# A change to a kernel

A Trainium2 kernel in Tile. Each change is traced through the code before it is run; then its result is given, and at the end why.

## The reference

~~~python
import numpy as np
def setup_inputs():
    batch, heads, seq, dim = (8, 12, 1024, 64)
    return {'Q': np.random.randn(batch, heads, seq, dim).astype(np.float32), 'K': np.random.randn(batch, heads, seq, dim).astype(np.float32), 'V': np.random.randn(batch, heads, seq, dim).astype(np.float32), 'stride': 64}
def reference(Q: np.ndarray, K: np.ndarray, V: np.ndarray, stride: int) -> np.ndarray:
    batch, heads, seq, dim = Q.shape
    scale = 1.0 / np.sqrt(dim)
    result = np.zeros_like(V)
    for i in range(seq):
        attend_positions = np.arange(0, seq, stride)
        q = Q[:, :, i:i + 1, :].copy()
        k = K[:, :, attend_positions, :].copy()
        v = V[:, :, attend_positions, :].copy()
        scores = np.einsum('bhqd,bhkd->bhqk', q, k) * scale
        weights = np.exp(scores - np.max(scores, axis=-1, keepdims=True))
        weights = weights / (np.sum(weights, axis=-1, keepdims=True) + 1e-10)
        result[:, :, i, :] = np.einsum('bhqk,bhkd->bhqd', weights, v)[:, :, 0, :]
    return result.astype(np.float32)
import numpy as _np_drawn
_drawn = setup_inputs
def setup_inputs():
    _np_drawn.random.seed(228257001)
    return _drawn()
~~~

## The kernel

This version passes the check below.

~~~python
import dataclasses
import math
from contextlib import ExitStack
import concourse.bass as bass
import concourse.tile as tile
from concourse import bass_utils, mybir
from concourse._compat import with_exitstack
FP32 = mybir.dt.float32
BF16 = mybir.dt.bfloat16
I16 = mybir.dt.int16
I32 = mybir.dt.int32
AF = mybir.ActivationFunctionType
ALU = mybir.AluOpType
def _ap_with(ap: bass.AP, new_ap, extra_offset: int = 0) -> bass.AP:
    return dataclasses.replace(
        ap, ap=[list(p) for p in new_ap], offset=ap.offset + extra_offset
    )
def _copy(nc, out: bass.AP, in_: bass.AP):
    sides = [
        mybir.BassSymbolicTensorAccessPattern(
            ap=side.ap, dtype=side.dtype, bass_ap=side,
            is_dma=True, for_custom_bir_dma=True,
        )
        for side in (in_, out)
    ]
    return nc.sync.add_instruction(
        mybir.InstDMACopy(
            name=nc.get_next_instruction_name(), engine=mybir.EngineType.SP,
            ins=sides[:1], outs=sides[1:], queue="qSPDynamicHW",
            mode="Copy",
        )
    )
class Program:
    ENGINES = ("PE", "DVE", "ACT", "POOL", "SP")
    def __init__(self, nc, tc):
        self.nc, self.tc, self.ops = nc, tc, []
        self.writer, self.readers = {}, {}
    def op(self, engine, fn, reads=(), writes=(), after=(), lane=None, gate=None, gates=()):
        i = len(self.ops)
        deps, own = set(after), set()
        for k in reads:
            deps.add(self.writer.get(k))
            own.add(self.writer.get(k))
        for k in writes:
            deps.update(self.readers.get(k, ()))
            deps.add(self.writer.get(k))
            own.add(self.writer.get(k))
        deps.discard(None)
        for k in reads:
            self.readers.setdefault(k, []).append(i)
        for k in writes:
            self.writer[k], self.readers[k] = i, []
        self.ops.append(dict(
            engine=engine, fn=fn, lane=lane or engine, deps=deps, own=own,
            gate=gate, gates=gates,
        ))
        return i
    def plan(self):
        known = {e: {} for e in self.ENGINES}
        before = {e: {} for e in self.ENGINES}
        signals = set()
        carriers = {}
        for i, o in enumerate(self.ops):
            if o["gate"]:
                carriers.setdefault(o["gate"], []).append(i)
        def learn(e, d):
            for k, v in self.ops[d]["done"].items():
                known[e][k] = max(known[e].get(k, -1), v)
        for i, o in enumerate(self.ops):
            e, waits = o["engine"], []
            if e == "PE":
                for gate, n in o["gates"]:
                    assert carriers[gate][n - 1] < i, (i, gate, n)
                    learn(e, carriers[gate][n - 1])
            for d in sorted(o["deps"], reverse=True):
                p = self.ops[d]
                if p["lane"] == e and (e == "PE" or d not in o["own"]):
                    continue
                if known[e].get(p["lane"], -1) >= d:
                    continue
                assert e != "PE", ("PE needs more gates", i, d, p["lane"])
                while self.ops[d]["gate"]:
                    assert any(self.ops[j]["lane"] == p["lane"] for j in range(d + 1, i)), (i, o, d, p)
                    d = next(j for j in range(d + 1, i) if self.ops[j]["lane"] == p["lane"])
                waits.append(d)
                learn(e, d)
            o["waits"] = waits
            signals.update(waits)
            done = dict(known[e])
            if o["lane"] == e:
                for k, v in before[e].items():
                    done[k] = max(done.get(k, -1), v)
                before[e] = done
            done[o["lane"]] = i
            o["done"] = done
        counts = {}
        for i, o in enumerate(self.ops):
            transfer = o["lane"] != o["engine"]
            o["step"] = 16 if transfer else int(i in signals or o["engine"] == "PE")
            if o["gate"]:
                assert not transfer and i not in signals
                o["step"] = 0
            if o["step"]:
                counts[o["lane"]] = counts.get(o["lane"], 0) + o["step"]
            o["count"] = counts.get(o["lane"], 0)
        return counts, list(carriers)
    def emit(self, pe):
        nc = self.nc
        engines = {
            "PE": nc.tensor, "DVE": nc.vector, "ACT": nc.scalar,
            "POOL": nc.gpsimd, "SP": nc.sync,
        }
        counts, names = self.plan()
        sems = {lane: self.tc.alloc_semaphore(f"at_{lane}") for lane in counts}
        gates = {name: self.tc.alloc_semaphore(f"gate_{name}") for name in names}
        with self.tc.tile_critical(no_gpsimd_drain=True):
            for o in self.ops:
                if o["engine"] == "PE":
                    continue
                for d in o["waits"]:
                    p = self.ops[d]
                    engines[o["engine"]].wait_ge(sems[p["lane"]], p["count"])
                r = o["fn"]()
                if o["gate"]:
                    r.then_inc(gates[o["gate"]], 1)
                elif o["step"]:
                    r.then_inc(sems[o["lane"]], o["step"])
            for lane, n in counts.items():
                if lane.startswith("out"):
                    nc.sync.wait_ge(sems[lane], n)
            pe(sems["PE"], gates)
@with_exitstack
def kernel_body(
    ctx: ExitStack,
    tc: tile.TileContext,
    Q: bass.AP,
    K: bass.AP,
    V: bass.AP,
    stride: int,
    out: bass.AP,
):
    nc = tc.nc
    B, H, S, D = Q.shape
    NK = S // stride
    scale = 1.0 / math.sqrt(D)
    P = 128
    HG = 4
    NG = B * H // HG
    NC = NG // 2
    SD = S * D
    KW = P + NK
    TURN = 4
    assert B * H == NG * HG and S == 1024 and D == 64 and NK == 16 and NG % TURN == 0
    QBUFS = 10
    OBUFS = 8
    sb = ctx.enter_context(tc.tile_pool(name="sb", bufs=1))
    ps = ctx.enter_context(tc.tile_pool(name="ps", bufs=1, space=bass.MemoryType.PSUM))
    edge = sb.tile([P, 32], FP32, name="edge")
    k_raw = sb.tile([P, NC, D], FP32, name="k_raw")
    v_raw = sb.tile([P, NC, D], FP32, name="v_raw")
    k_bf = sb.tile([P, NC, D], BF16, name="k_bf")
    identity = sb.tile([P, P], BF16, name="identity")
    qn = [sb.tile([P, 32 * D], FP32, name=f"qn{i}") for i in range(QBUFS)]
    qb = [sb.tile([P, 32 * D], BF16, name=f"qb{i}") for i in range(2)]
    out_sb = [sb.tile([P, 4, 8, D], FP32, name=f"out_sb{i}") for i in range(OBUFS)]
    qt = [sb.tile([P, 32 * D], BF16, name=f"qt{i}") for i in range(2)]
    rec = [sb.tile([P, 8, 4], FP32, name=f"rec{i}") for i in range(2)]
    w_all = sb.tile([P, 2, 8, P], BF16, name="w_all")
    v_all = sb.tile([P, 4, 4 * D + 4], BF16, name="v_all")
    w_bufs, v_bufs = [w_all[:, i] for i in range(2)], [v_all[:, i] for i in range(4)]
    k_t = sb.tile([P, NG + 1, 2, KW], BF16, name="k_t")
    k_r = sb.tile([P, NC, D], BF16, name="k_r")
    v_bf = sb.tile([P, NC, D], BF16, name="v_bf")
    v_rep = sb.tile([P, NC, 2, D], BF16, name="v_rep")
    perm_v = sb.tile([P, 2, 2, 2, 2, NK], BF16, name="perm_v")
    s_sel = sb.tile([P, 4], BF16, name="s_sel")
    mask = sb.tile([P, 4, D], BF16, name="mask")
    sc_ps = [ps.tile([P, 512], FP32, name=f"sc{i}") for i in range(2)]
    o_ps = [ps.tile([P, 3, 512], FP32, name=f"o{i}") for i in range(2)]
    prog = Program(nc, tc)
    op = prog.op
    stored = {}
    blocks = ((0, 3), (3, 2), (5, 3))
    def load(g):
        n = P if g < 2 else 32
        op("SP", lambda: _copy(
            nc, qn[g % QBUFS],
            _ap_with(Q, [[HG * SD // n, n], [1, HG * SD // n]], g * HG * SD),
        ), writes=[f"qn{g % QBUFS}{h}" for h in range(2)], lane=f"q{g % QBUFS}")
    kv_src = [[stride * D, P], [2 * HG * SD, NC], [1, D]]
    def load_rows(name, tile_, src):
        op("SP", lambda: nc.sync.dma_start(tile_, _ap_with(src, kv_src)),
           writes=[name], lane=name)
    load_rows("k_raw", k_raw, K)
    load(0)
    load_rows("v_raw", v_raw, V)
    for g in range(1, QBUFS):
        load(g)
    op("POOL", lambda: nc.gpsimd.memset(identity, 0.0), writes=["identity"])
    op("POOL", lambda: nc.gpsimd.affine_select(
        out=identity, in_=identity, compare_op=ALU.not_equal, fill=1.0, base=0,
        pattern=[[-1, P]], channel_multiplier=1,
    ), reads=["identity"], writes=["identity"])
    id_v = identity.rearrange("p (c b a k) -> p c b a k", c=2, b=2, a=2)
    for c in range(2):
        for a in range(2):
            op("POOL", lambda c=c, a=a: nc.gpsimd.tensor_copy(
                out=perm_v[:, c, a],
                in_=id_v[:, c, :, a].unsqueeze(2).to_broadcast([P, 2, 2, NK]),
            ), reads=["identity"], writes=[f"perm{c}{a}"])
    op("DVE", lambda: nc.vector.memset(k_t, 0.0),
       writes=[f"k_t{m}{c}{s}" for m in range(2) for c in range(2) for s in range(4)],
       gate="scaled")
    op("DVE", lambda: nc.vector.memset(w_all, 0.0),
       writes=[f"w{i}{a}" for i in range(2) for a in range(2)], gate="scaled")
    op("DVE", lambda: nc.vector.tensor_reduce(
        out=s_sel, in_=identity.rearrange("p (h s k) -> p s h k", h=2, s=4),
        op=ALU.max, axis=mybir.AxisListType.XY,
    ), reads=["identity"], writes=["s_sel"])
    op("POOL", lambda: nc.gpsimd.tensor_copy(
        out=v_all[:, :, 4 * D :], in_=s_sel.unsqueeze(1).to_broadcast([P, 4, 4])
    ), reads=["s_sel"], writes=["ones"])
    op("POOL", lambda: nc.gpsimd.tensor_copy(
        out=mask, in_=s_sel.unsqueeze(2).to_broadcast([P, 4, D])
    ), reads=["s_sel"], writes=["mask"])
    halves = (slice(0, 4), slice(4, NC))
    def key_rows(m):
        part = halves[m]
        op("ACT", lambda: nc.scalar.copy(k_bf[:, part], k_raw[:, part]),
           reads=["k_raw"], writes=[f"k_bf{m}"])
        op("DVE", lambda: nc.vector.transpose(
            k_r[:, part].rearrange("p n d -> p (n d)").bitcast(I32),
            k_bf[:, part].rearrange("p n d -> p (n d)").bitcast(I32),
        ), reads=[f"k_bf{m}"], writes=[f"k_r{m}"])
    def keys(m, c, s):
        part = halves[m]
        src, dst, col = 32 * (2 * c + s % 2), 32 * (2 * (s % 2) + s // 2), NK + 32 * s
        e, fn = ("POOL", nc.gpsimd.tensor_copy) if m == 0 and s >= 2 else ("ACT", nc.scalar.copy)
        op(e, lambda: fn(
            k_t[dst : dst + 32, 2 * part.start + c : 2 * part.stop : 2, :, col : col + NK],
            k_r[src : src + 32, part].rearrange(
                "p n (a k f) -> p a n f k", a=2, f=2
            )[:, s // 2],
        ), reads=[f"k_r{m}"] + ["mask", "turn"] * (e == "POOL"),
           writes=[f"k_t{m}{c}{s}"] + ["turn"] * (e == "POOL"), gate="copied" if (m, c, s) == (0, 1, 1) else None)
    def value_sums(n):
        rows = o_ps[n][:, 0:2, 0 : NC // 2 * D].rearrange("p c (n d) -> p c n d", d=D)
        for c in range(2):
            r = nc.tensor.matmul(
                rows[:, c], lhsT=perm_v[:, c].rearrange("p a b e k -> p (a b e k)"),
                rhs=v_bf[:, 6 * n : 6 * n + 6], start=True, stop=True,
            )
        return r
    def value_rows(n):
        op("PE", None, reads=["v_bf"] + [f"perm{c}{a}" for c in range(2) for a in range(2)],
           writes=[f"o{n}"], gates=[("value", 1)])
        rows = o_ps[n][:, 0:2, 0 : NC // 2 * D].rearrange("p c (n d) -> p c n d", d=D)
        op("DVE", lambda: nc.vector.tensor_copy(
            out=v_rep[:, 6 * n : 6 * n + 6].rearrange("p n c d -> p c n d"), in_=rows
        ), reads=[f"o{n}"], writes=[f"v_rep{n}"])
    def values(g):
        v = v_bufs[g % 4]
        op("POOL", lambda: nc.gpsimd.tensor_tensor(
            out=v[:, 0 : 4 * D].rearrange("p (s d) -> p s d", s=4), in0=mask,
            in1=v_rep[:, g // 2, g % 2].unsqueeze(1).to_broadcast([P, 4, D]),
            op=ALU.mult,
        ), reads=["mask", "v_rep0", "v_rep1"], writes=[f"v{g % 4}"], gate="masked")
    half = 16 * D
    def cast(g):
        q, b = qn[g % QBUFS], qb[g % 2]
        op("ACT", lambda: nc.scalar.copy(b[:, half:], q[:, half:]),
           reads=[f"qn{g % QBUFS}1"], writes=[f"qb{g % 2}1"])
        op("POOL", lambda: nc.gpsimd.tensor_copy(out=b[:, 0:half], in_=q[:, 0:half]),
           reads=[f"qn{g % QBUFS}0"] + [f"qb{g % 2}1"] * (g >= 3) + ["turn"] * (g < 2),
           writes=[f"qb{g % 2}0"] + ["turn"] * (g < 2))
    def transpose(g):
        k_in = {0: "00", 1: "01", 8: "10", 9: "11"}.get(g)
        op("DVE", lambda: nc.vector.transpose(qt[g % 2].bitcast(I32), qb[g % 2].bitcast(I32)),
           reads=[f"qb{g % 2}0", f"qb{g % 2}1"] + [f"k_t{k_in}{s}" for s in range(4) if k_in],
           writes=[f"qt{g % 2}"], gate="turned")
    def scores(g):
        s = g % 2
        op("PE", None,
           reads=[f"qt{g % 2}"] + [f"k_t{int(min(g, NG - 1) >= 8)}{g % 2}{i}" for i in range(4)],
           writes=[f"sc{s}0", f"sc{s}1"], gates=[("turned", g + 1)])
        if g == NG:
            return
        sc, w = sc_ps[s], w_bufs[g % 2]
        for a in range(2):
            wa = w[64 * a : 64 * a + 64]
            op("ACT", lambda a=a, wa=wa: nc.scalar.activation(
                out=_ap_with(wa, [wa.ap[0], [P, 8], [1, 2], [2, 32]], extra_offset=64 * a),
                in_=sc[64 * a : 64 * a + 64].rearrange("p (t x q) -> p t x q", t=8, x=2),
                func=AF.Exp, bias=0.0, scale=scale,
            ), reads=[f"sc{s}{a}"], writes=[f"w{g % 2}{a}"], gate="raised" if a else None,
               after=[stored[g - OBUFS]] if a and g >= OBUFS else [])
    def outputs(g, c):
        t = (3 * g + c) % 2
        o_buf, o_key, to_key = o_ps[t], f"o{t}", f"out{g % OBUFS}{c}"
        i0, n = blocks[c]
        op("PE", None, reads=[f"w{g % 2}0", f"w{g % 2}1", f"v{g % 4}", "ones"], writes=[o_key],
           gates=[
               [("raised", g + 1), ("masked", g + 1), ("scaled", 2 * g + 2)],
               [("copied", g + 1)], [("scaled", 2 * g + 3)],
           ][c])
        slot = out_sb[g % OBUFS]
        r = rec[g % 2][:, i0 : i0 + n]
        o = o_buf[:, 0:n, 0 : 4 * D].rearrange("p i (s d) -> p i s d", s=4)
        to = slot[:, :, i0 : i0 + n].rearrange("p s i d -> p i s d")
        by = r.unsqueeze(3).to_broadcast([P, n, 4, D])
        r_key = f"rec{g % 2}{c}"
        sums = op("DVE", lambda: nc.vector.reciprocal(r, o_buf[:, 0:n, 4 * D : 4 * D + 4]),
                  reads=[o_key], writes=[r_key])
        if c < 2:
            op("DVE", lambda: nc.vector.tensor_tensor(out=to, in0=o, in1=by, op=ALU.mult),
               reads=[o_key, r_key], writes=[to_key], gate="scaled")
        else:
            op("ACT", lambda: nc.scalar.copy(to, o), reads=[o_key], writes=[to_key, f"copy{g}"],
               after=[sums])
            op("POOL", lambda: nc.gpsimd.tensor_tensor(out=to, in0=to, in1=by, op=ALU.mult),
               reads=[to_key, r_key], writes=[to_key])
    def store(g):
        o = out_sb[g % OBUFS]
        stored[g] = op("SP", lambda: _copy(
            nc,
            _ap_with(out, [[16 * D, P], [2 * SD, 2], [1, 16 * D]], g * HG * SD),
            _ap_with(o, [o.ap[0], [1, 1], [1, 32 * D]]),
        ), reads=[f"out{g % OBUFS}{c}" for c in range(3)], lane=f"out{g % OBUFS}")
    key_rows(0)
    for s in range(4):
        keys(0, 0, s)
    cast(0)
    transpose(0)
    for s in range(4):
        keys(0, 1, s)
    scores(0)
    cast(1)
    op("POOL", lambda: nc.gpsimd.tensor_copy(out=v_bf, in_=v_raw), reads=["v_raw"],
       writes=["v_bf"], gate="value")
    value_rows(0)
    transpose(1)
    value_rows(1)
    values(0)
    values(1)
    cast(2)
    for g in range(NG):
        if g + 2 < NG:
            transpose(g + 2)
        if g + 3 < NG:
            cast(g + 3)
        if g + 2 < NG:
            values(g + 2)
        scores(g + 1)
        for c in range(3):
            outputs(g, c)
        if g == 1:
            key_rows(1)
        if 2 <= g < 6:
            for i in range(2 * g - 4, 2 * g - 2):
                keys(1, i // 4, i % 4)
        op("ACT", lambda: nc.scalar.nop(), reads=[f"copy{g}"], gate="copied")
        if g == NG - 2:
            op("DVE", lambda: nc.vector.nop(), gate="turned")
        store(g)
        if g + QBUFS < NG:
            load(g + QBUFS)
    def pe_stream(done, gates):
        pe = nc.tensor
        def score_products(g, k):
            for e in range(2):
                for f in range(2):
                    r = pe.matmul(
                        sc_ps[g % 2], lhsT=k_t[:, k, f, NK * (1 - e) : NK * (1 - e) + P],
                        rhs=_ap_with(
                            qt[g % 2], [qt[g % 2].ap[0], [D, 8], [16 * D, 2], [2, 32]],
                            extra_offset=8 * D * e + f,
                        ),
                        start=e + f == 0, stop=e + f == 2,
                    )
            r.then_inc(done, 1)
        pe.wait_ge(gates["turned"], 1)
        score_products(0, 0)
        pe.wait_ge(gates["value"], 1)
        for n in range(2):
            value_sums(n).then_inc(done, 1)
        with pe.Fori(0, NG // TURN) as turn:
            for j in range(TURN):
                pe.wait_ge(gates["turned"], j + 2)
                score_products(j + 1, turn * TURN + (j + 1))
                for c, (i0, n) in enumerate(blocks):
                    if c == 0:
                        pe.wait_ge(gates["raised"], j + 1)
                        pe.wait_ge(gates["masked"], j + 1)
                    if c == 1:
                        pe.wait_ge(gates["copied"], j + 1)
                    else:
                        pe.wait_ge(gates["scaled"], 2 * j + 2 + c // 2)
                    for i in range(n):
                        r = pe.matmul(
                            o_ps[(3 * j + c) % 2][:, i, 0 : 4 * D + 4],
                            lhsT=w_bufs[j % 2][:, i0 + i], rhs=v_bufs[j % 4],
                            start=True, stop=True,
                        )
                    r.then_inc(done, 1)
            for name, n in (("turned", 1), ("raised", 1), ("masked", 1), ("scaled", 2), ("copied", 1)):
                pe.sem_inc(gates[name], -n * TURN)
    prog.emit(pe_stream)
_INS = ['Q', 'K', 'V', 'stride']
_OUTS = [((8, 12, 1024, 64), 'float32')]
_NUMBERS = {'stride': 64}
def kernel(**inputs):
    import numpy as _np
    import concourse.bacc as _bacc
    import concourse.tile as _tile
    from concourse import mybir as _mybir
    from concourse.bass_utils import run_bass_kernel_spmd as _run
    nc = _bacc.Bacc("TRN2", target_bir_lowering=False, num_devices=1)
    arrays, args = {}, []
    for name in _INS:
        if name in _NUMBERS:
            args.append(_NUMBERS[name])
            continue
        a = _np.ascontiguousarray(inputs[name])
        if a.dtype.kind in "iu":
            a = a.astype(_np.int64)
        arrays[f"in_{name}_dram"] = a
        args.append(nc.dram_tensor(f"in_{name}_dram", a.shape, _mybir.dt.from_np(a.dtype), kind="ExternalInput").ap())
    for i, (shape, dtype) in enumerate(_OUTS):
        dt = _mybir.dt.from_np(_np.dtype(dtype))
        args.append(nc.dram_tensor(f"out_{i}_dram", shape, dt, kind="ExternalOutput").ap())
    with _tile.TileContext(nc) as tc:
        kernel_body(tc, *args)
    r = _run(nc, [arrays], core_ids=[0])
    got = tuple(r.results[0][f"out_{i}_dram"] for i in range(len(_OUTS)))
    return got[0]
~~~

## The check

Each version is built for the chip and then run in the instruction-level simulator with its race detector on. The run must end, and the outputs must be finite and agree with the reference within bounds. A version can fail by a data race, a semaphore race, a deadlock, NaN or inf, wrong values, a read of memory that it has not written, or a refusal by the build. The simulator fills memory that was never written with NaN and refuses most reads of bytes that still belong to an earlier tile. Tile gives a tile its slot at its first write; tiles of one tag take their slots in the order in which the code first writes them, while other ready work may be reordered; a deadlock over slots is found when the kernel is built.

## Change 1, to the kernel above

~~~diff
--- before.py
+++ after.py
@@ -35,7 +35,7 @@
     def __init__(self, nc, tc):
         self.nc, self.tc, self.ops = nc, tc, []
         self.writer, self.readers = {}, {}
-    def op(self, engine, fn, reads=(), writes=(), after=(), lane=None, gate=None, gates=()):
+    def op(self, engine, fn, reads=(), writes=(), after=(), lane=None, gate=None, gates=(), looped=False, last=False):
         i = len(self.ops)
         deps, own = set(after), set()
         for k in reads:
@@ -52,7 +52,7 @@
             self.writer[k], self.readers[k] = i, []
         self.ops.append(dict(
             engine=engine, fn=fn, lane=lane or engine, deps=deps, own=own,
-            gate=gate, gates=gates,
+            gate=gate, gates=gates, last=last, looped=looped or engine == "PE",
         ))
         return i
     def plan(self):
@@ -67,24 +67,27 @@
             for k, v in self.ops[d]["done"].items():
                 known[e][k] = max(known[e].get(k, -1), v)
         for i, o in enumerate(self.ops):
-            e, waits = o["engine"], []
-            if e == "PE":
-                for gate, n in o["gates"]:
-                    assert carriers[gate][n - 1] < i, (i, gate, n)
-                    learn(e, carriers[gate][n - 1])
+            e, waits, gate_waits = o["engine"], [], list(o["gates"])
+            for gate, n in o["gates"]:
+                assert carriers[gate][n - 1] < i, (i, gate, n)
+                learn(e, carriers[gate][n - 1])
             for d in sorted(o["deps"], reverse=True):
                 p = self.ops[d]
                 if p["lane"] == e and (e == "PE" or d not in o["own"]):
                     continue
                 if known[e].get(p["lane"], -1) >= d:
                     continue
-                assert e != "PE", ("PE needs more gates", i, d, p["lane"])
-                while self.ops[d]["gate"]:
-                    assert any(self.ops[j]["lane"] == p["lane"] for j in range(d + 1, i)), (i, o, d, p)
-                    d = next(j for j in range(d + 1, i) if self.ops[j]["lane"] == p["lane"])
-                waits.append(d)
+                assert not o["looped"], ("needs more gates", i, e, d, p["lane"])
+                while d is not None and self.ops[d]["gate"]:
+                    later = (j for j in range(d + 1, i) if self.ops[j]["lane"] == p["lane"])
+                    d = next(later, None)
+                if d is None:
+                    d = self.ops.index(p)
+                    gate_waits.append((p["gate"], carriers[p["gate"]].index(d) + 1))
+                else:
+                    waits.append(d)
                 learn(e, d)
-            o["waits"] = waits
+            o["waits"], o["gates"] = waits, gate_waits
             signals.update(waits)
             done = dict(known[e])
             if o["lane"] == e:
@@ -96,15 +99,16 @@
         counts = {}
         for i, o in enumerate(self.ops):
             transfer = o["lane"] != o["engine"]
-            o["step"] = 16 if transfer else int(i in signals or o["engine"] == "PE")
+            o["step"] = 16 if transfer else int(i in signals or o["engine"] == "PE" or o["last"])
             if o["gate"]:
-                assert not transfer and i not in signals
+                assert not transfer and i not in signals, (i, o)
                 o["step"] = 0
+            assert o["step"] or o["gate"] or not o["looped"], (i, o)
             if o["step"]:
                 counts[o["lane"]] = counts.get(o["lane"], 0) + o["step"]
             o["count"] = counts.get(o["lane"], 0)
         return counts, list(carriers)
-    def emit(self, pe):
+    def emit(self, loops):
         nc = self.nc
         engines = {
             "PE": nc.tensor, "DVE": nc.vector, "ACT": nc.scalar,
@@ -114,9 +118,13 @@
         sems = {lane: self.tc.alloc_semaphore(f"at_{lane}") for lane in counts}
         gates = {name: self.tc.alloc_semaphore(f"gate_{name}") for name in names}
         with self.tc.tile_critical(no_gpsimd_drain=True):
+            for e in ("ACT", "DVE", "POOL"):
+                engines[e].addr_align(128, max_nops=0)
             for o in self.ops:
-                if o["engine"] == "PE":
+                if o["looped"]:
                     continue
+                for gate, n in o["gates"]:
+                    engines[o["engine"]].wait_ge(gates[gate], n)
                 for d in o["waits"]:
                     p = self.ops[d]
                     engines[o["engine"]].wait_ge(sems[p["lane"]], p["count"])
@@ -125,10 +133,10 @@
                     r.then_inc(gates[o["gate"]], 1)
                 elif o["step"]:
                     r.then_inc(sems[o["lane"]], o["step"])
-            for lane, n in counts.items():
-                if lane.startswith("out"):
-                    nc.sync.wait_ge(sems[lane], n)
-            pe(sems["PE"], gates)
+            nc.sync.wait_ge(sems["POOL"], counts["POOL"])
+            for loop in loops:
+                loop(sems, gates)
+        return [(sems[lane], n) for lane, n in counts.items() if lane.startswith("out")]
 @with_exitstack
 def kernel_body(
     ctx: ExitStack,
@@ -150,9 +158,11 @@
     SD = S * D
     KW = P + NK
     TURN = 4
-    assert B * H == NG * HG and S == 1024 and D == 64 and NK == 16 and NG % TURN == 0
+    ROUNDS = 8
+    assert B * H == NG * HG and S == 1024 and D == 64 and NK == 16 and NG % TURN == NG % ROUNDS == 0
     QBUFS = 10
     OBUFS = 8
+    LAST = 1
     sb = ctx.enter_context(tc.tile_pool(name="sb", bufs=1))
     ps = ctx.enter_context(tc.tile_pool(name="ps", bufs=1, space=bass.MemoryType.PSUM))
     edge = sb.tile([P, 32], FP32, name="edge")
@@ -188,12 +198,12 @@
             _ap_with(Q, [[HG * SD // n, n], [1, HG * SD // n]], g * HG * SD),
         ), writes=[f"qn{g % QBUFS}{h}" for h in range(2)], lane=f"q{g % QBUFS}")
     kv_src = [[stride * D, P], [2 * HG * SD, NC], [1, D]]
-    def load_rows(name, tile_, src):
+    def load_rows(name, tile_, src, lane):
         op("SP", lambda: nc.sync.dma_start(tile_, _ap_with(src, kv_src)),
-           writes=[name], lane=name)
-    load_rows("k_raw", k_raw, K)
+           writes=[name], lane=lane)
+    load_rows("k_raw", k_raw, K, f"out{OBUFS - 2}")
     load(0)
-    load_rows("v_raw", v_raw, V)
+    load_rows("v_raw", v_raw, V, f"out{OBUFS - 1}")
     for g in range(1, QBUFS):
         load(g)
     op("POOL", lambda: nc.gpsimd.memset(identity, 0.0), writes=["identity"])
@@ -235,7 +245,10 @@
     def keys(m, c, s):
         part = halves[m]
         src, dst, col = 32 * (2 * c + s % 2), 32 * (2 * (s % 2) + s // 2), NK + 32 * s
-        e, fn = ("POOL", nc.gpsimd.tensor_copy) if m == 0 and s >= 2 else ("ACT", nc.scalar.copy)
+        e, fn = (
+            ("DVE", nc.vector.tensor_copy) if m else
+            ("POOL", nc.gpsimd.tensor_copy) if s >= 2 else ("ACT", nc.scalar.copy)
+        )
         op(e, lambda: fn(
             k_t[dst : dst + 32, 2 * part.start + c : 2 * part.stop : 2, :, col : col + NK],
             k_r[src : src + 32, part].rearrange(
@@ -253,11 +266,11 @@
         return r
     def value_rows(n):
         op("PE", None, reads=["v_bf"] + [f"perm{c}{a}" for c in range(2) for a in range(2)],
-           writes=[f"o{n}"], gates=[("value", 1)])
+           writes=[f"o{n}"], gates=[("masked", 1)], gate="out")
         rows = o_ps[n][:, 0:2, 0 : NC // 2 * D].rearrange("p c (n d) -> p c n d", d=D)
         op("DVE", lambda: nc.vector.tensor_copy(
             out=v_rep[:, 6 * n : 6 * n + 6].rearrange("p n c d -> p c n d"), in_=rows
-        ), reads=[f"o{n}"], writes=[f"v_rep{n}"])
+        ), reads=[f"o{n}"], writes=[f"v_rep{n}"], gates=[("out", n + 1)])
     def values(g):
         v = v_bufs[g % 4]
         op("POOL", lambda: nc.gpsimd.tensor_tensor(
@@ -271,13 +284,15 @@
         op("ACT", lambda: nc.scalar.copy(b[:, half:], q[:, half:]),
            reads=[f"qn{g % QBUFS}1"], writes=[f"qb{g % 2}1"])
         op("POOL", lambda: nc.gpsimd.tensor_copy(out=b[:, 0:half], in_=q[:, 0:half]),
-           reads=[f"qn{g % QBUFS}0"] + [f"qb{g % 2}1"] * (g >= 3) + ["turn"] * (g < 2),
-           writes=[f"qb{g % 2}0"] + ["turn"] * (g < 2))
+           reads=[f"qn{g % QBUFS}0"] + [f"qb{g % 2}1"] * (g >= 2) + ["turn"] * (g < 2),
+           writes=[f"qb{g % 2}0"] + ["turn"] * (g < 2), gate="cast")
+    def turn_over(g):
+        return nc.vector.transpose(qt[g % 2].bitcast(I32), qb[g % 2].bitcast(I32))
     def transpose(g):
-        k_in = {0: "00", 1: "01", 8: "10", 9: "11"}.get(g)
-        op("DVE", lambda: nc.vector.transpose(qt[g % 2].bitcast(I32), qb[g % 2].bitcast(I32)),
+        k_in = {0: "00", 1: "01"}.get(g)
+        op("DVE", lambda: turn_over(g),
            reads=[f"qb{g % 2}0", f"qb{g % 2}1"] + [f"k_t{k_in}{s}" for s in range(4) if k_in],
-           writes=[f"qt{g % 2}"], gate="turned")
+           writes=[f"qt{g % 2}"], gate="turned", gates=[("cast", g + 1)], looped=g >= 2)
     def scores(g):
         s = g % 2
         op("PE", None,
@@ -294,49 +309,57 @@
                 func=AF.Exp, bias=0.0, scale=scale,
             ), reads=[f"sc{s}{a}"], writes=[f"w{g % 2}{a}"], gate="raised" if a else None,
                after=[stored[g - OBUFS]] if a and g >= OBUFS else [])
+    def parts(g, c):
+        i0, n = blocks[c]
+        r = rec[g % 2][:, i0 : i0 + n]
+        o = o_ps[(3 * g + c) % 2][:, 0:n, 0 : 4 * D].rearrange("p i (s d) -> p i s d", s=4)
+        to = out_sb[g % OBUFS][:, :, i0 : i0 + n].rearrange("p s i d -> p i s d")
+        return r, o, to, r.unsqueeze(3).to_broadcast([P, n, 4, D])
     def outputs(g, c):
         t = (3 * g + c) % 2
-        o_buf, o_key, to_key = o_ps[t], f"o{t}", f"out{g % OBUFS}{c}"
-        i0, n = blocks[c]
+        o_key, to_key = f"o{(3 * g + c) % 2}", f"out{g % OBUFS}{c}"
         op("PE", None, reads=[f"w{g % 2}0", f"w{g % 2}1", f"v{g % 4}", "ones"], writes=[o_key],
            gates=[
-               [("raised", g + 1), ("masked", g + 1), ("scaled", 2 * g + 2)],
+               [("raised", g + 1), ("masked", g + 2), ("scaled", 2 * g + 2)],
                [("copied", g + 1)], [("scaled", 2 * g + 3)],
-           ][c])
-        slot = out_sb[g % OBUFS]
-        r = rec[g % 2][:, i0 : i0 + n]
-        o = o_buf[:, 0:n, 0 : 4 * D].rearrange("p i (s d) -> p i s d", s=4)
-        to = slot[:, :, i0 : i0 + n].rearrange("p s i d -> p i s d")
-        by = r.unsqueeze(3).to_broadcast([P, n, 4, D])
+           ][c], gate="out")
+        r, o, to, by = parts(g, c)
         r_key = f"rec{g % 2}{c}"
-        sums = op("DVE", lambda: nc.vector.reciprocal(r, o_buf[:, 0:n, 4 * D : 4 * D + 4]),
-                  reads=[o_key], writes=[r_key])
+        sums = op("DVE", None, reads=[o_key], writes=[r_key], gates=[("out", 3 * g + c + 3)],
+                  gate="own" if c < 2 else None, looped=True)
         if c < 2:
-            op("DVE", lambda: nc.vector.tensor_tensor(out=to, in0=o, in1=by, op=ALU.mult),
-               reads=[o_key, r_key], writes=[to_key], gate="scaled")
+            op("DVE", None, reads=[o_key, r_key], writes=[to_key], gate="scaled",
+               gates=[("own", 2 * g + c + 1)], looped=True)
         else:
             op("ACT", lambda: nc.scalar.copy(to, o), reads=[o_key], writes=[to_key, f"copy{g}"],
                after=[sums])
             op("POOL", lambda: nc.gpsimd.tensor_tensor(out=to, in0=to, in1=by, op=ALU.mult),
-               reads=[to_key, r_key], writes=[to_key])
-    def store(g):
+               reads=[to_key, r_key], writes=[to_key], last=g == NG - 1)
+    def send(g):
         o = out_sb[g % OBUFS]
-        stored[g] = op("SP", lambda: _copy(
+        return _copy(
             nc,
             _ap_with(out, [[16 * D, P], [2 * SD, 2], [1, 16 * D]], g * HG * SD),
             _ap_with(o, [o.ap[0], [1, 1], [1, 32 * D]]),
-        ), reads=[f"out{g % OBUFS}{c}" for c in range(3)], lane=f"out{g % OBUFS}")
+        )
+    def store(g):
+        stored[g] = op("SP", lambda: send(g), reads=[f"out{g % OBUFS}{c}" for c in range(3)], lane=f"out{g % OBUFS}")
     key_rows(0)
+    key_rows(1)
     for s in range(4):
         keys(0, 0, s)
+    for s in range(4):
+        keys(1, 0, s)
     cast(0)
     transpose(0)
     for s in range(4):
         keys(0, 1, s)
+    for s in range(4):
+        keys(1, 1, s)
     scores(0)
     cast(1)
     op("POOL", lambda: nc.gpsimd.tensor_copy(out=v_bf, in_=v_raw), reads=["v_raw"],
-       writes=["v_bf"], gate="value")
+       writes=["v_bf"], gate="masked")
     value_rows(0)
     transpose(1)
     value_rows(1)
@@ -344,27 +367,41 @@
     values(1)
     cast(2)
     for g in range(NG):
-        if g + 2 < NG:
-            transpose(g + 2)
+        transpose(g + 2)
         if g + 3 < NG:
             cast(g + 3)
+        elif g + 1 < NG:
+            op("POOL", lambda: nc.gpsimd.nop(), reads=[f"qb{(NG - 1) % 2}0"], gate="cast")
         if g + 2 < NG:
             values(g + 2)
         scores(g + 1)
         for c in range(3):
             outputs(g, c)
-        if g == 1:
-            key_rows(1)
-        if 2 <= g < 6:
-            for i in range(2 * g - 4, 2 * g - 2):
-                keys(1, i // 4, i % 4)
-        op("ACT", lambda: nc.scalar.nop(), reads=[f"copy{g}"], gate="copied")
-        if g == NG - 2:
-            op("DVE", lambda: nc.vector.nop(), gate="turned")
-        store(g)
+        if g + 1 < NG:
+            op("ACT", lambda: nc.scalar.nop(), reads=[f"copy{g}"], gate="copied")
+        if g < NG - LAST:
+            store(g)
         if g + QBUFS < NG:
             load(g + QBUFS)
-    def pe_stream(done, gates):
+    def dve_stream(sems, gates):
+        dve = nc.vector
+        with dve.Fori(0, NG // ROUNDS):
+            for j in range(ROUNDS):
+                dve.wait_ge(gates["cast"], j + 3)
+                turn_over(j).then_inc(gates["turned"], 1)
+                for c in range(3):
+                    r, o, to, by = parts(j, c)
+                    dve.wait_ge(gates["out"], 3 * j + c + 3)
+                    sums = dve.reciprocal(r, o_ps[(3 * j + c) % 2][:, 0 : blocks[c][1], 4 * D : 4 * D + 4])
+                    if c == 2:
+                        sums.then_inc(sems["DVE"], 1)
+                        continue
+                    sums.then_inc(gates["own"], 1)
+                    dve.wait_ge(gates["own"], 2 * j + c + 1)
+                    dve.tensor_tensor(out=to, in0=o, in1=by, op=ALU.mult).then_inc(gates["scaled"], 1)
+            for name, n in (("cast", 1), ("out", 3), ("own", 2)):
+                dve.sem_inc(gates[name], -n * ROUNDS)
+    def pe_stream(sems, gates):
         pe = nc.tensor
         def score_products(g, k):
             for e in range(2):
@@ -377,12 +414,12 @@
                         ),
                         start=e + f == 0, stop=e + f == 2,
                     )
-            r.then_inc(done, 1)
+            r.then_inc(sems["PE"], 1)
         pe.wait_ge(gates["turned"], 1)
         score_products(0, 0)
-        pe.wait_ge(gates["value"], 1)
+        pe.wait_ge(gates["masked"], 1)
         for n in range(2):
-            value_sums(n).then_inc(done, 1)
+            value_sums(n).then_inc(gates["out"], 1)
         with pe.Fori(0, NG // TURN) as turn:
             for j in range(TURN):
                 pe.wait_ge(gates["turned"], j + 2)
@@ -390,7 +427,7 @@
                 for c, (i0, n) in enumerate(blocks):
                     if c == 0:
                         pe.wait_ge(gates["raised"], j + 1)
-                        pe.wait_ge(gates["masked"], j + 1)
+                        pe.wait_ge(gates["masked"], j + 2)
                     if c == 1:
                         pe.wait_ge(gates["copied"], j + 1)
                     else:
@@ -401,10 +438,16 @@
                             lhsT=w_bufs[j % 2][:, i0 + i], rhs=v_bufs[j % 4],
                             start=True, stop=True,
                         )
-                    r.then_inc(done, 1)
+                    r.then_inc(gates["out"], 1)
             for name, n in (("turned", 1), ("raised", 1), ("masked", 1), ("scaled", 2), ("copied", 1)):
                 pe.sem_inc(gates[name], -n * TURN)
-    prog.emit(pe_stream)
+    pending = prog.emit([dve_stream, pe_stream])
+    with tc.tile_critical(sync_engine=mybir.EngineType.DVE, no_gpsimd_drain=True) as landed:
+        for sem, n in pending:
+            nc.vector.wait_ge(sem, n)
+    tc.no_sync_barrier()
+    end = send(NG - 1)
+    tc.declare_no_dep(end.ins, landed, reason="waits for the older stores alone")
 _INS = ['Q', 'K', 'V', 'stride']
 _OUTS = [((8, 12, 1024, 64), 'float32')]
 _NUMBERS = {'stride': 64}
~~~

### Trace

1. The diff, hunk by hunk.
- `op` gains `looped` and `last`; PE ops count as looped.
- `plan`: `gates` are learned on every engine; a dependency on a gate carrier with no later op on its lane becomes a wait on the gate; looped ops must need no further wait.
- `emit`: `addr_align` on ACT, DVE, POOL; non-looped ops emit gate waits; SP ends on `sems["POOL"]`; the "out" lane counts are returned.
- `ROUNDS = 8`, `LAST = 1`.
- K and V loads move to lanes `out6`, `out7`.
- `keys` with m=1 moves to DVE.
- `value_rows`: PE waits ("masked", 1) and carries "out"; the DVE copy waits ("out", n+1).
- `cast`: the POOL copy carries the new gate "cast".
- `transpose` waits ("cast", g+1), looped for g ≥ 2, called up to g = 25.
- `outputs`: gates "out", "own"; "masked" threshold g+2.
- Prologue: `key_rows(1)` and `keys(1, ·, ·)` move up; `v_bf` carries "masked".
- Main loop: POOL nops on "cast"; the last "copied" nop and `store(23)` are dropped.
- New `dve_stream`: 3 trips of 8 groups, subtracting 8, 24, 16 from cast, out, own.
- `pe_stream`: increments go to `gates["out"]`.
- Tail: DVE waits for the older stores, then `send(23)`.

2. Does "cast" balance? Carriers: `cast(0..23)` give 24; the `elif g + 1 < NG` nop fires at g = 21, 22. Total 26. The loop waits `j + 3`; in trip r the value is increments − 8r, so group g needs g+3 increments. g=0 needs `cast(2)`; g=23 needs 26. `turn_over(j)` uses parity j%2 = (g+2)%2. Balanced to the last trip.

3. Does "out" balance? `value_sums` gives 2, then 3 per group, 74 in all. Wait `3 * j + c + 3` with −24 per trip: g=0, c=0 needs 3; g=8, c=0 needs 27 increments; g=23, c=2 needs 74. Only PE increments and only DVE waits and subtracts, so each threshold names one matmul group.

4. "own": the reciprocal increments, `2 * j + c + 1` is waited, 16 per trip are subtracted after the last wait has seen 16. The read of `rec` by `tensor_tensor` is behind that wait, which closes the same-engine read-after-write.

5. "masked", "scaled", "turned", "copied" on PE. "masked": `v_bf` is carrier 1, `values(g)` is carrier g+2, last 25; PE waits `j + 2` with −4 per trip, g=23 needs 25. "scaled": two memsets plus two per group; g=23, c=2 needs 49 of 50. "turned": `transpose(g+1)` is carrier g+2; g=23 needs 25 of 26. "copied": `keys(0,1,1)` plus 23 nops is 24; g=23 needs 24. All are reachable.

6. Which new waits can `plan` place on a gate? The branch `gate_waits.append((p["gate"], carriers[p["gate"]].index(d) + 1))` holds an absolute carrier number, and `emit` issues it as `wait_ge(gates[gate], n)` on a non-looped engine. The gates are decremented inside the PE and DVE loops. The question: does any dependency reach this branch on a gate that a loop decrements? The `while` loop skips forward to the first later op of the lane without a gate, and only among ops traced before i.

7. `cast(g+3)` at iteration g. The ACT copy writes `qb{(g+1)%2}1`, last read by `transpose(g+1)` (gate "turned"). Later DVE ops of iteration g−1 include the c=2 reciprocal with `gate=None`, so the wait goes to `sems["DVE"]`. The POOL copy reads the ACT half, since `g >= 2`, and learns the same. For g=0, `cast(3)` follows `transpose(1)`, then the ungated copy in `value_rows(1)`. No fallback here. `cast(2)` depends on `transpose(0)`, followed by the ungated `keys(1,1,·)`.

8. `values(g+2)` writes `v{(g+2)%4}`, read by the PE ops of `outputs(g−2)`, which now carry "out". The skip passes the gated PE ops and lands on `scores(g)`, traced at iteration g−1, ungated, counted on `sems["PE"]`. POOL may also already know it through the ACT copy. Closed by an ordinary wait.

9. `load(g+10)` writes `qn{g%10}0`, read by the POOL `cast(g)` with gate "cast". SP has just run `store(g)`, which waits on the ungated POOL multiply of group g, a later POOL op. Known already, so no wait is added.

10. `values(0)` and `values(1)` on POOL read `mask`, `v_rep0`, `v_rep1`: ungated writers. The POOL `cast(0)` and `cast(1)` carry the key "turn". `cast(0)` writes "turn" with gate "cast"; the next reader is `keys(0, 1, 2)` on POOL, and it is in `own`. Between them the traced ops are `transpose(0)` (DVE), `keys(0,1,0)`, `keys(0,1,1)` (ACT). No POOL op, so the fallback gives ("cast", 1) on POOL. This wait sits before `cast(1)`, long before DVE subtracts 8, and is met only by `cast(0)`. `cast(1)` then depends on ungated `keys(0,1,3)`. The nops at g = 21, 22 read `qb10`, written by `cast(23)` at iteration 20; the POOL multiply of group 20 follows, ungated, after `values(22)`. Ordinary wait.

11. `store(g)` reads `out·0`, `out·1`, written by "scaled" ops, and `out·2`. Sorted in reverse, the POOL multiply comes first; it knows the c=2 reciprocal, whose `done` sets DVE to that later index. Covered. `sems["DVE"]` counts: the c=2 reciprocal is looped and ungated, so it must signal; the ACT copy's `after=[sums]` makes it. The loop increments once per group, matching the plan.

12. Looped-op asserts. `transpose(g+2)` overwrites `qt{g%2}`, read by `scores(g)`; DVE learned a later PE op through "out" of group g−1. For g=0, `value_rows` gates cover `scores(0)`. `scores(9)` reads `k_t11·`, DVE ops before `transpose(1)`. DVE writes into `out_sb` after `stored[g−8]` through "raised" then "out". The reciprocal's overwrite of `rec·2`, read by the POOL multiply of g−2: `cast(g+1)` precedes that multiply in iteration g−2, but `transpose(g+2)` waits on `cast(g+2)` from iteration g−1, which follows it. `transpose(24)`, `transpose(25)` rely on the nops likewise. A POOL nop completes on the sequencer, and the Trainium skill, "PSUM — Partial Sum Buffer", warns that an increment on a nop is no completion signal. The first nop waits for multiply 20 by step 10. The second nop (g=22) has its writer known and no wait; multiply 21 precedes it, with `values(23)` before that.

13. That leaves one question: group 23's reciprocal c=2 overwrites `rec[1][:, 5:8]`, which multiply 21 reads. `plan` treats carrier 26, the unwaited nop, as covering it, and multiply 22 has not been waited on. Another chain? The Exp of group 23 waits on `stored[15]` only; `values(23)` precedes multiply 21; ACT has no wait on POOL after `cast(23)`. PE's "masked" 25 is `values(23)`, earlier than multiply 21. The nop's increment can fire once multiply 21 is dispatched, so no completion orders that read before the write.

14. Lanes `out6`, `out7`: the loads count 16, first stores 32, and each store starts long after the load was waited. Tail: `sems["POOL"]` final count on SP precedes `send(23)`; `last` makes that multiply signal, and it follows the DVE writes of group 23. What `addr_align` and `declare_no_dep` accept is not shown.

15. Weighing. All gate counts balance and the fallback wait is sound. The open fault is step 13: POOL's read of `rec[1]` in group 21 against DVE's write in group 23, linked only by a nop's increment. It exists on every schedule as an ordering gap, though the detector may credit a nop with the queue's earlier work; the ACT nop on "copied" has an explicit wait and is a different case. The forecast is a data race, with a pass as the main alternative.

Verdict before the run: it fails with a data race (chance of passing: 46 in 100).

### Result

The version failed with a data race.

~~~text
RaceCondition: Single-core race (core 0)
WRITE(rec1_89) without proper synchronization with prior op READ(rec1_89) which is Pool instruction #88, but this WRITE is only synchronized with Pool instructions through #87.
Prior Instruction I-574 :  PL TensorTensor wait:S[at_ACT]>=48 out=[dt.float32@out_sb5_83_set+320:[[2048, 128], [64, 3], [512, 4], [1, 64]]] in=[dt.float32@out_sb5_83_set+320:[[2048, 128], [64, 3], [512, 4], [1, 64]], dt.float32@rec1_89_set+20:[[32, 128], [1, 12], [0, 64]]] op=AluOpType.mult  update:S[at_POOL]++1
Current Instruction I-697 : DVE Reciprocal wait:S[gate_out]>=26 out=[dt.float32@rec1_89_set+20:[[32, 128], [1, 12]]] in=[dt.float32@o1_102_set+256:[[1536, 128], [512, 3], [1, 4]]]  update:S[at_DVE]++1
~~~

## Trying a fix

Step 13 found this fault: `rec1` is `rec[1]`, the read on `out_sb5` is multiply 21, and `gate_out>=26` is `j = 7`, `c = 2`, group 23. Pool is synchronized through #87, short of #88. The nop at g = 22 must wait for multiply 21, so its read must name that result.

~~~diff
--- before.py
+++ after.py
@@ -372,5 +372,5 @@
             cast(g + 3)
         elif g + 1 < NG:
-            op("POOL", lambda: nc.gpsimd.nop(), reads=[f"qb{(NG - 1) % 2}0"], gate="cast")
+            op("POOL", lambda: nc.gpsimd.nop(), reads=[f"out{(g - 1) % OBUFS}2"], gate="cast")
         if g + 2 < NG:
             values(g + 2)
~~~

The nops at g = 21 and 22 now wait for multiplies 20 and 21. Their increments, 25 and 26 of "cast", therefore order the `rec` overwrites of groups 22 and 23. Multiply 21 already signals for `store(21)`, so no count changes, and it needs nothing from DVE group 23, so no cycle arises. The remaining risk is the tail, `send(NG - 1)` with `declare_no_dep`, which the first message may have hidden; a pass is more likely. Chance of passing: 84 in 100.

The patched version passed the check.

The pass confirms that the race is gone; the patched version was not run on a chip. The patch cures the fault. The forecast's "now wait for multiplies 20 and 21" is half true: the g = 21 nop already waited for multiply 20, so only the g = 22 nop gains a wait. It gives up the overlap of multiply 21 with the turn that opens group 23 on DVE, which waits for "cast" 26.

## Why change 1 failed

The rule is in the Trainium skill, "PSUM — Partial Sum Buffer": an increment on a nop follows dispatch of the earlier work, not its completion. `plan` credits the nop with that work all the same, so the `looped` assert stays silent. A chip has the same gap, so the multiply could read overwritten reciprocals (not run). In the passing kernel the reciprocal was not looped, so `plan` could give it its own wait on `sems["POOL"]`.

The trace in hindsight. The forecast was right, by the right cause. Steps 12 and 13 decided it.

Four false details, none affecting the finding. Step 7, "so the wait goes to `sems["DVE"]`": for g ≥ 1 ACT already knows that reciprocal through the copy's `after=[sums]`, so no wait is emitted. Step 8, "Closed by an ordinary wait": POOL has already learned those PE ops from the wait of multiply g−1 on the ACT copy, so no wait is emitted there either. Step 10, "Ordinary wait": this holds for the g = 21 nop only; step 12 itself finds that the g = 22 nop gets none. Step 13, "waits on `stored[15]` only": group 23's first Exp also waits on `sems["PE"]` for `scores(23)`.

The result settles step 15's doubt: the detector does not credit a nop with earlier queue work. Step 14 rested on unprinted `addr_align` and `declare_no_dep`; the patched version keeps both and passes. No second fault showed.

To carry over. Where a nop carries a semaphore increment in place of an engine instruction, list every hazard that the increment has to order. Check that each nop, the last included, comes after a wait or an explicit drain that proves the completion of the instruction that it must cover.
